# A change to a kernel

A Trainium2 kernel in Tile. Each change is traced through the code before it is run; then its result is given, and at the end why.

## The inputs

From the reference program:

~~~python
D_MODEL = 1024
BATCH = 1
SEQ = 1024
DEPTH = 1
GRID_W = 64
CTX_LEN = 256
HEAD_DIM = 64
W_SC = D_MODEL // 4
W_NA = D_MODEL // 2
NA_HEADS = W_NA // HEAD_DIM
W_CF = D_MODEL // 4
D_MIX = W_SC + W_NA + W_CF
SC_K = 3
CF_K = 31
NA_ROWS = 8
NA_COLS = 16
NORM_EPS = 1e-6
LN_EPS = 1e-5
PROJ_SIZES = [W_SC] * 4 + [W_NA] * 4 + [W_CF] * 3
PROJ_SPLITS = [int(s) for s in np.cumsum(PROJ_SIZES)[:-1]]
D_PROJ = int(sum(PROJ_SIZES))
_first_inputs = first_inputs
_narrow_inputs = first_inputs
A_HEADS = 4
A_HEAD_DIM = 64
A_WIDTH = A_HEADS * A_HEAD_DIM
IDX_HEADS = 4
IDX_DIM = 64
TOPK_MAX = 256
B_GROUPS = 4
B_WIDTH = 256
B_GROUP_DIM = B_WIDTH // B_GROUPS
CHUNK = 128
C_HEADS = 4
C_HEAD_DIM = 32
C_V_DIM = 2 * C_HEAD_DIM
C_WIDTH = C_HEADS * C_V_DIM
N_BRANCH = 3
D_FF = 4 * D_MODEL
Q_BLOCK = 128
EPS = 1e-6
NEG = -1e30
N_IN = sum(IN_SIZES)
_first_inputs_2 = second_inputs
_narrow_inputs_2 = second_inputs
BRANCH_WIDTH = 512
ATTN_HEADS = 8
ATTN_KV_HEADS = 2
WINDOW = 128
def setup_inputs(seed=0):
    out = dict(first_inputs(seed))
    for name, value in second_inputs(seed + 1).items():
        if name != "x":
            out[name + "_2"] = value
    for name, value in third_inputs(seed + 2).items():
        if name != "x":
            out[name + "_3"] = value
    return out
def setup_inputs(seed=0):
    import zlib
    import numpy as np
    out = dict(_drawn_inputs(seed))
    spreads = {}
    factors = {'ctx': 8.0, 'c_ctx': 8.0, 'diff_lambda_2': 26.744, 'attn_sinks_3': 6.074, 'ssd_D_3': 7.962}
    for name, (base, spread) in spreads.items():
        noise = np.random.default_rng([zlib.crc32(name.encode()), seed]).standard_normal(out[name].shape)
        drawn = base * np.exp(spread * noise) if base else spread * noise
        out[name] = __import__('jax').numpy.asarray(drawn.astype(out[name].dtype))
    for name, factor in factors.items():
        out[name] = (out[name] * factor).astype(out[name].dtype)
    return out
~~~

## The kernel

This version passes the check below. Parts that the changes do not touch are left out, as marked.

~~~python
# ... lines 1 to 3 stand in the diff
import concourse.tile as tile
from concourse import mybir
F32 = mybir.dt.float32
F32R = mybir.dt.float32r
I32 = mybir.dt.int32
BF16 = mybir.dt.bfloat16
F16 = mybir.dt.float16
AF = mybir.ActivationFunctionType
OP = mybir.AluOpType
PSUM = bass.MemoryType.PSUM
X = mybir.AxisListType.X
T = 1024
D = 1024
H = 512
NEG = -1e30
NT = 37
LATER_CONV = 3000
LATER_TOPK = 6000
# ... lines 22 to 29 stand in the diff
    def __init__(self):
        self.parts, self.at, self.n = [], {}, 0
    def add(self, name, a):
        assert a.shape[0] == 128 and a.ndim == 2, (name, a.shape)
        self.at[name] = (self.n, a.shape[1])
        self.parts.append(a)
        self.n += a.shape[1]
    def vec(self, name, v):
        self.add(name, v.reshape(-1, 128).T)
    def array(self):
        return np.ascontiguousarray(np.concatenate(self.parts, axis=1))
def blocks(w, kt, cols):
    kk, nn = w.shape
    g = kk // (128 * kt)
    b = nn // cols
    a = w.reshape(g, kt, 128, b, cols).transpose(3, 0, 2, 1, 4)
    return np.ascontiguousarray(a.reshape(b * g, 128, kt * cols))
def mblocks(w, mt):
    kk, nn = w.shape
    kt = kk // 128
    b = nn // (128 * mt)
    a = w.reshape(kt, 128, b, mt, 128).transpose(2, 1, 3, 0, 4)
    return np.ascontiguousarray(a.reshape(b, 128, mt * kt * 128))
def const_pack():
    p = Pack()
    i = np.arange(128)
    f = np.float32
    p.add("ident", np.eye(128, dtype=f))
    p.add("ones2", (i[:, None] // 64 == np.arange(2)[None]).astype(f))
    p.add("ones", np.ones((128, 1), f))
    rel = i[:, None] + 128 - np.arange(256)[None]
# ... lines 61 to 91 left out
def lay_out(inp):
# ... lines 93 to 122 left out
    p.add("kn", rep(g["attn_k_norm_3"][0]))
# ... lines 124 to 169 left out
class Kernel:
    def __init__(self, ctx, tc, A, prm, row, cst):
# ... lines 172 to 178 left out
        self.ps = pool("ps", 3, space=PSUM)
        self.pt = pool("pt", 2, space=PSUM)
        self.po = pool("po", 1, space=PSUM)
        self.sp = None
        self.filler = None
# ... lines 184 to 190 left out
    def smalls(self):
        with self.tc.tile_pool(name=self.name("small"), bufs=1) as self.sp:
            yield
    @contextmanager
    def later(self, n):
        self.tc.cur_priority += n
        yield
# ... lines 198 to 201 left out
    def t(self, dt=F32, shape=(128, 1024), name="t"):
        return self.tp.tile(list(shape), dt, tag="t", name=self.name(name))
    def half(self, dt=F32, n=H, name="h"):
        return self.hp.tile([128, n], dt, tag="h", name=self.name(name))
    def small(self, n, dt=F32, name="s", tag=None, bufs=None):
        kw = {} if bufs is None else {"bufs": bufs}
# ... lines 208 to 227 left out
    def p(self, name, i=None, n=1):
        o, w = self.prm_at[name]
        return self.prm[:, o:o + w] if i is None else self.prm[:, o + i:o + i + n]
# ... lines 231 to 244 left out
    def in_order(self, ins):
        if self.last_load is not None:
# ... lines 247 to 253 left out
    def prefetch(self, *srcs):
        for src in srcs:
            if str(src) not in [key for key, _ in self.loaded]:
                self.loaded.append((str(src), self.load(src)))
# ... lines 258 to 269 left out
    def mm3_steps(self, ps, lh, ll, rh, rl, n):
        mm = self.nc.tensor.matmul
        for k in range(n):
            mm(ps, lh(k), rh(k), start=(k == 0), stop=False)
            mm(ps, ll(k), rh(k), start=False, stop=False)
            mm(ps, lh(k), rl(k), start=False, stop=(k == n - 1))
            yield
    def mm3(self, *args):
        for _ in self.mm3_steps(*args):
            pass
    def dense_steps(self, srcs, act, kt, epi, lead=0, halves=(0, 1), beside=None):
        mt = 8 // kt
        m0 = 0
        for i0 in ([0] if lead else []) + list(range(lead, len(srcs))):
            grp = range(0, lead) if (lead and i0 == 0) else [i0]
            ws = [self.weights(srcs[i]) for i in grp]
            self.prefetch(*srcs[grp[-1] + 1:grp[-1] + 1 + AHEAD])
            for i in grp:
                if beside is not None:
                    beside(i)
            for hf in halves:
                for j, (wh, wl) in enumerate(ws):
                    for m in range(mt):
                        ps = self.bank(self.acc)
                        sl = lambda w: (lambda k: w[:, (m * kt + k) * 128:(m * kt + k + 1) * 128])
                        yield from self.mm3_steps(ps, sl(wh), sl(wl), lambda k: act[k][hf][:, :H],
                                                  lambda k: act[k][hf][:, H:], kt)
                        epi(m0 + j * mt + m, hf, ps)
            m0 += mt * len(ws)
    def dense(self, *args, **kw):
        for _ in self.dense_steps(*args, **kw):
            pass
    def fill(self, n=1):
        for _ in range(n):
# ... lines 304 to 309 stand in the diff
            w = lambda i: (lambda k: ws[k // 4][i][:, (k % 4) * 256:(k % 4 + 1) * 256])
            for tt in range(ntok // 2):
                ps = self.bank(self.acc)
                for j in range(2):
                    tk = tt * 2 + j
                    self.mm3(ps[:, j * 256:(j + 1) * 256], lambda k: lhs(k, tk)[0], lambda k: lhs(k, tk)[1], w(0), w(1), 8)
                epi(g, tt, ps)
    def toks(self, act):
        def f(k, tk):
            a = act[k][tk // 4]
            o = (tk % 4) * 128
            return a[:, o:o + 128], a[:, H + o:H + o + 128]
        return f
    def acts(self, n, halves=(0, 1)):
        return [{hf: self.t(F32R, name="act") for hf in halves} for _ in range(n)]
    def split_into(self, slot, src, o=0, he="act", le="pool"):
        n = src.shape[1]
        self.split(src, slot[:, o:o + n], slot[:, H + o:H + o + n], he, le)
    def rsqrt(self, out, v, n):
        nc = self.nc
        y = self.small(n, name="rsy", tag=f"rsy{n}", bufs=2)
        a = self.small(n, name="rsa", tag=f"rsa{n}", bufs=2)
        nc.vector.tensor_scalar(y.bitcast(I32), v.bitcast(I32), 1, None, op0=OP.logical_shift_right)
        nc.vector.tensor_scalar(y.bitcast(I32), y.bitcast(I32), -1.0, 1597463007.0, op0=OP.mult, op1=OP.add)
        for i in range(3):
            nc.vector.tensor_tensor(a, y, v, OP.mult)
            nc.vector.scalar_tensor_tensor(a, a, -0.5, y, op0=OP.mult, op1=OP.mult)
            nc.vector.scalar_tensor_tensor(out if i == 2 else y, a, 1.5, y, op0=OP.add, op1=OP.mult)
    def colsum(self, cols, rhs=None):
        rhs = self.c("ones") if rhs is None else rhs
        w = rhs.shape[1]
        ps = self.bank(self.ps)
# ... lines 342 to 345 left out
    def rstd(self, cols, scale, eps, rhs=None):
        ps = self.colsum(cols, rhs)
        n = ps.shape[1]
        v = self.small(n, name="var", tag=f"var{n}", bufs=2)
        self.nc.vector.tensor_scalar(v, ps, scale, eps, op0=OP.mult, op1=OP.add)
# ... lines 351 to 354 left out
        ps = self.bank(pool or self.ps)
# ... lines 356 to 361 left out
    def silu2(self, out, src, tmp):
        nc = self.nc
        nc.scalar.activation(tmp, src, AF.Tanh, scale=0.5)
        nc.vector.scalar_tensor_tensor(out, tmp, 1.0, src, op0=OP.add, op1=OP.mult)
def pipeline(n, stages):
    for t in range(n + len(stages) - 1):
        for s, f in enumerate(stages):
            if f is not None and 0 <= t - s < n:
                f(t - s)
class SumSq:
    def __init__(self, k):
        self.k, self.a, self.slot = k, {}, None
    def add(self, key, src, scale=None):
        k = self.k
        sq = k.half(name="sq")
        if scale is None:
            k.nc.scalar.activation(sq, src, AF.Square)
        else:
            k.nc.scalar.activation(sq, src, AF.Square, scale=scale)
        if key in self.a:
            k.nc.vector.tensor_tensor(self.a[key], self.a[key], sq, OP.add)
        else:
            if self.slot is None:
# ... lines 385 to 387 left out
def hs(hf):
    return slice(hf * H, (hf + 1) * H)
def taps(s):
    return slice(max(0, -s), T - max(0, s)), slice(max(0, s), T + min(0, s))
def block1(k, x_out):
# ... lines 393 to 409 left out
    k.silu2(sc, cc, tt)
# ... lines 411 to 422 left out
    def mod_columns(part, rows):
        ps = k.bank(k.pt)
        for j in range(2):
            r = k.half(name="mrow")[:4]
# ... lines 427 to 446 left out
        r, _ = k.rstd(k.tiles4(ss.a[hf]), 1.0 / D, 1e-6)
# ... lines 448 to 464 left out
    W = A["w1"]
# ... lines 466 to 469 left out
    for f in range(2):
# ... lines 471 to 473 left out
        def epi(m, hf, ps, p=p, u=u, zg=zg):
            if m == 0:
                nc.scalar.activation(p[:, hs(hf)], ps, AF.Copy, scale=0.5)
            elif m == 1:
                t = k.half()
                nc.scalar.activation(t, ps, AF.Tanh, scale=0.5)
                nc.vector.scalar_tensor_tensor(u[:, hs(hf)], t, 1.0, p[:, hs(hf)],
                                               op0=OP.add, op1=OP.mult)
            else:
                t = k.half()
                k.silu2(zg[:, hs(hf)], ps, t)
        k.dense([W[20 + f], W[22 + f], W[24 + f]], act, 8, epi, lead=3 if f == 0 else 0)
        sg_cf.append(zg)
        up.append(u)
# ... lines 488 to 493 left out
    r, _ = k.rstd([[sq[i // 4][:, (i % 4) * 256 + tt * 128:(i % 4) * 256 + tt * 128 + 128] for i in range(8)]
                   for tt in range(2)], 1.0 / D, 1e-6)
    R = k.bcast(r)[:, :256]
    cact = []
    for i in range(2):
        hh, hl = k.t(F32R, name="ch"), k.t(F32R, name="cl")
        for j in range(4):
            m = i * 4 + j
            s = slice(j * 256, (j + 1) * 256)
            u = k.half(name="cu")[:, :256]
# ... lines 504 to 507 left out
            cact.append((hh[:, s], hl[:, s]))
    conv = []
    w0 = k.prm_at["conv_cf"][0]
    with k.later(LATER_CONV):
        for f in range(2):
# ... lines 513 to 519 left out
            conv.append(a)
    for f in range(2):
        zh = k.t(name="zh")
        u = k.t(name="su")
        sg = k.t(name="sg")
        def epi(m, hf, ps, f=f, zh=zh, u=u, sg=sg):
            if m == 0:
                nc.scalar.copy(zh[:, hs(hf)], ps)
            elif m == 1:
                nc.vector.tensor_tensor(u[:, hs(hf)], zh[:, hs(hf)], ps, OP.mult)
            elif m == 2:
                k.silu2(sg[:, hs(hf)], ps, k.half())
            else:
                nc.vector.scalar_tensor_tensor(sg[:, hs(hf)], sg[:, hs(hf)], 0.5, ps, op0=OP.mult, op1=OP.mult)
        k.dense([W[0 + f], W[4 + f], W[6 + f], W[2 + f]], act, 8, epi)
# ... lines 535 to 540 left out
        nc.vector.tensor_tensor(y[f], cv, sg, OP.mult)
    for hf in range(2):
# ... lines 543 to 552 left out
        r, _ = k.rstd([[sq[f][:, j * 128:(j + 1) * 128] for f in range(2)] for j in range(4)], 1.0 / 256, 1e-5)
        R = k.bcast(r)
        for f in range(2):
            nc.vector.scalar_tensor_tensor(conv[f][:, s], conv[f][:, s], k.p("ln_cf_g", f), R, op0=OP.mult, op1=OP.mult)
            nc.gpsimd.tensor_scalar(conv[f][:, s], conv[f][:, s], k.p("ln_cf_b", f), 0.0, op0=OP.add, op1=OP.add)
            k.silu2(conv[f][:, s], conv[f][:, s], up[f][:, s])
# ... lines 559 to 563 left out
    k.dense_tok([A["w1v"][i] for i in range(4)],
                lambda i, tk: [a[:, tk * 128:(tk + 1) * 128] for a in cact[i]], epi_vc, ntok=2)
    kk = [k.t(F32R, name="k") for _ in range(8)]
    kc2 = [k.half(F32R, name="kc") for _ in range(4)]
# ... lines 568 to 572 left out
    for m in range(4):
        wh, wl = k.weights(W[12 + m])
        sl = lambda w: (lambda i: w[:, i * 128:(i + 1) * 128])
        for hf in range(2):
# ... lines 577 to 580 left out
        ps = k.bank(k.acc)
# ... lines 582 to 585 left out
    def epi_v(g, tt, ps):
        st = k.half(name="vst")
        nc.scalar.copy(st, ps)
        nc.sync.dma_start(vd[2 * tt:2 * tt + 2, :, g * 256:(g + 1) * 256].rearrange("a p n -> p a n"),
                          st.rearrange("p (a n) -> p a n", a=2))
# ... lines 591 to 593 left out
    def epi_q(m, hf, ps):
        for c in range(2):
            o = qr[2 * hf + c].rearrange("p (cb m r c) -> p cb m r c", cb=2, m=4, r=8)[:, :, m]
            nc.scalar.activation(o, ps.rearrange("p (r cb c) -> p cb r c", r=8, cb=4)[:, 2 * c:2 * c + 2, ::-1, ::-1], AF.Copy, scale=0.125)
    rows2 = [k.bank(k.ps) for _ in range(2)]
    k.dense([W[8 + m] for m in range(4)], act, 8, epi_q, beside=lambda i: mod_rows(2, i, rows2))
    def g_dense(*ms, **kw):
        def epi_g(m, hf, ps):
            k.silu2(y[2 + ms[m]][:, hs(hf)], ps, k.half())
        k.dense([W[16 + m] for m in ms], act, 8, epi_g, **kw)
# ... lines 604 to 616 left out
    masks, qs, st = {}, {}, {}
    def na_load(i):
# ... lines 619 to 642 left out
        st[i] = dict(h=h, rh=rh, cb=cb, tile_i=tile_i, b=b, nr=nr, r0=NA_R0[rh], c0=NA_C0[cb], C=NA_C[cb], n=n)
    def na_scores(i):
        z = st[i]
        h, nr, r0, c0, C, n = (z[v] for v in ("h", "nr", "r0", "c0", "C", "n"))
        z["bm"] = k.half(n=512, name="bm")
# ... lines 648 to 655 left out
    def na_softmax(i):
        z = st[i]
# ... lines 658 to 670 left out
    def na_values(i):
        z = st.pop(i)
# ... lines 673 to 676 left out
        for s in range(3):
            w = min(4, nr - 4 * s) * C
            nc.tensor.transpose(pa[:w, s * 128:(s + 1) * 128], P[:, s * 4 * C:s * 4 * C + w], k.c("ident"))
            chunks.append((w, s, vr[cb, r0 // 4 + s][:w, h * 64:(h + 1) * 64]))
        for s in range(2):
            nc.tensor.transpose(pb[:, s * 128:(s + 1) * 128], P[:, n + s * 128:n + (s + 1) * 128], k.c("ident"))
            chunks.append((128, 4 + s, vc[:, s * 512 + h * 64:s * 512 + (h + 1) * 64]))
# ... lines 684 to 692 left out
        if hh == 0:
            na_o[0] = k.bank(k.po)[:, :128]
# ... lines 695 to 702 left out
    pipeline(64, [na_load, None, na_scores, na_softmax, na_values])
# ... lines 704 to 708 left out
    def load_x(m):
        x.append(k.t(name="x1"))
        k.in_order(nc.sync.dma_start(x[m], A["xT"][m]))
    def epi_o(hf):
        def f(m, _, ps):
            nc.vector.scalar_tensor_tensor(x[m][:, hs(hf)], ps, mod[:, 16 + m, 0:1], x[m][:, hs(hf)],
                                           op0=OP.mult, op1=OP.add)
            x_out(m, hf, x[m])
        return f
    for hf in range(2):
        k.dense([A["w1o"][m] for m in range(8)], ya, 8, epi_o(hf), halves=(hf,),
# ... lines 720 to 725 left out
class Renorm:
    def __init__(self, k, g1, g2=None, early=0):
# ... lines 728 to 731 left out
        if g2 is not None:
# ... lines 733 to 736 left out
    def add(self, m, hf, x):
        self.s1.add(hf, x[:, hs(hf)])
        if self.g2 is not None:
            self.s2.add(hf, x[:, hs(hf)], scale=self.g1[:, m:m + 1])
    def finish(self, hf, x):
        k, nc = self.k, self.k.nc
        if self.g2 is None:
# ... lines 744 to 755 left out
        if hf:
            for _ in range(self.n_early):
                self.early.append(k.t(name="early"))
# ... lines 759 to 765 left out
        if self.g2 is not None:
# ... lines 767 to 771 left out
    def __call__(self, m, hf, x):
        if m is None:
# ... lines 774 to 776 left out
def merge(k, act, gates, branch, y, kt, merged):
# ... lines 778 to 780 left out
    for m in range(8):
# ... lines 782 to 784 left out
        if first:
            merged.append(k.t(name="mg"))
        sl = lambda w, o=0: (lambda i: w[:, (o + i) * 128:(o + i + 1) * 128])
        for hf in range(2):
# ... lines 789 to 793 left out
            tg = k.half(name="tg")
            nc.scalar.activation(tg, ps, AF.Tanh, scale=0.5)
            if first:
                nc.vector.scalar_tensor_tensor(merged[m][:, hs(hf)], tg, 1.0, pu, op0=OP.add, op1=OP.mult)
            else:
                nc.vector.scalar_tensor_tensor(tg, tg, 1.0, pu, op0=OP.add, op1=OP.mult)
                nc.gpsimd.tensor_tensor(merged[m][:, hs(hf)], merged[m][:, hs(hf)], tg, OP.add)
def transposed(k, P, n, evac, put):
    nc = k.nc
    out = []
    for b0 in range(0, n // 128, 4):
        nb = min(4, n // 128 - b0)
        pt = k.bank(k.pt)
        for j in range(nb):
            nc.tensor.transpose(pt[:, j * 128:(j + 1) * 128], P[:, (b0 + j) * 128:(b0 + j + 1) * 128], k.c("ident"))
        PT = k.half(name="PT")
        if evac(b0 // 4) == "act":
            nc.scalar.copy(PT[:, :nb * 128], pt[:, :nb * 128])
        else:
            nc.vector.tensor_copy(PT[:, :nb * 128], pt[:, :nb * 128])
        out.append((b0, nb, PT))
    for b0, nb, PT in out:
        for j in range(nb):
            put(b0 + j, PT[:, j * 128:(j + 1) * 128])
def block2(k, act, xs, x_out):
    nc, A = k.nc, k.A
    W = A["w2"]
    dn = [k.dp.tile([2, 256, T], F32, name=n) for n in ("dq", "dk")]
    def epi_c(m, hf, ps):
        f, side = divmod(m, 2)
        h, l = k.half(F32R, name="ch"), k.half(F32R, name="cl")
        nc.scalar.copy(h, ps)
# ... lines 826 to 832 stand in the diff
    k.dense_tok([A["w2v"][2 + i] for i in range(2)], k.toks(act), epi_cv)
    val = lambda v, tk, h: v[tk // 4][:, (tk % 4) * 256 + h * 64:(tk % 4) * 256 + (h + 1) * 64]
    k.load_rows()
    causalr = k.small(128, F32R, name="causalr")
    nc.vector.tensor_copy(causalr, k.r("causal"))
    lt = k.small(4, name="lam")
    junk = k.small(32, name="junk")
    lq = k.r("lam")
    for j in range(2):
        nc.vector.tensor_tensor_reduce(junk, lq[:, 64 * j:64 * j + 32], lq[:, 64 * j + 32:64 * j + 64], 1.0, 0.0,
                                       op0=OP.mult, op1=OP.add, accum_out=lt[:, j:j + 1])
    nc.scalar.activation(lt[:, 0:2], lt[:, 0:2], AF.Exp)
    nc.vector.scalar_tensor_tensor(lt[:, 2:3], lt[:, 1:2], 0.2, lt[:, 0:1], op0=OP.subtract, op1=OP.subtract)
    yc = [k.t(name="yc") for _ in range(2)]
    stack, st = {}, {}
    SC = 32 ** -0.5
    def d_load(n):
        h, i = divmod(n, 8)
        if i == 0:
            for cm in range(2):
                for side in range(2):
                    a = stack[h, cm, side] = k.t(F32R, name="stack")
                    src = dn[side]
                    row = (2 * h + cm) * 32
                    dup, part = [0, 2], [256 * T, 2]
                    o = [[T, 32], [1, T]]
                    for j in range(2):
                        nc.sync.dma_start(a[j * 64:(j + 1) * 64].bitcast(F32),
                                          bass.AP(tensor=src.tensor, offset=src.offset + row * T + (j * 256 * T if side else 0),
                                                  ap=[dup if side else part] + o))
    def d_scores(n):
        h, i = divmod(n, 8)
        w = (i + 1) * 128
        z = st[n] = dict(S=[])
        for cm in range(2):
            q, kk = stack[h, cm, 0], stack[h, cm, 1]
            k.fill(D_FILL)
            for c in range((w + H - 1) // H):
# ... lines 871 to 876 left out
                z["S"].append((cm, c, m, ps))
    def d_softmax(n):
        h, i = divmod(n, 8)
        w = (i + 1) * 128
        z = st[n]
        nch = len(z["S"]) // 2
        s = k.small(16, name="dst", tag="dst", bufs=4)
        E = z["E"] = [k.t(name="e") for _ in range(2)]
        for cm in range(2):
# ... lines 886 to 893 left out
            for c in range(nch):
                _, _, m, ps = z["S"][cm * nch + c]
                nc.scalar.activation(E[cm][:, c * H:c * H + m], ps[:, :m], AF.Exp, bias=s[:, 12 + cm:13 + cm], scale=SC,
# ... lines 897 to 903 left out
    def d_values(n):
# ... lines 905 to 907 left out
        o = k.bank(k.po)[r, :128]
        def put(c, pt):
            nc.tensor.matmul(o, val(cv, c, h), pt, start=(c == 0), stop=(c == i))
        transposed(k, st.pop(n)["E"][0], (i + 1) * 128, lambda b: "act", put)
        nc.scalar.copy(yc[pr][r, i * 128:(i + 1) * 128], o)
    iq, ikw = [], []
    def i_steps(m):
        if m == 2:
            ikw.append(k.t(name="ikw"))
        else:
            iq.extend(k.t(F32R, name="iq") for _ in range(2))
        def epi(_, hf, ps):
            if m == 2:
                nc.scalar.copy(ikw[0][:, hs(hf)], ps)
                return
            for hh in range(2):
                r, o = slice(hh * 64, hh * 64 + 64), slice(64 - hh * 64, 128 - hh * 64)
                a = iq[2 * m + hh][:, hs(hf)]
                nc.scalar.copy(a[r], ps[r])
                nc.vector.tensor_tensor(a[o], ps[r], a[r].bitcast(F32), OP.subtract)
        yield from k.dense_steps([W[m]], act, 8, epi)
    ikhl, ikts = [], []
    iw = k.small(32, name="iw")
    def i_keys():
        ikt = k.half(name="ikt")
        ikts.append(ikt)
        mv = k.small(16, name="mv")
        st = k.small(48, name="st")
        for b in range(2):
            pt = k.bank(k.pt)
            for j in range(4):
                t0 = (b * 4 + j) * 128
                nc.tensor.transpose(pt[:, j * 128:(j + 1) * 128], ikw[0][:, t0:t0 + 128], k.c("ident"))
            v = pt.rearrange("p (j n) -> p j n", j=4)
            nc.vector.tensor_copy(ikt[:, b * 256:(b + 1) * 256].rearrange("p (j n) -> p j n", j=4), v[:, :, :64])
            nc.vector.tensor_scalar(iw[:, b * 16:(b + 1) * 16].rearrange("p (j n) -> p j n", j=4), v[:, :, 64:68], 0.5, None,
                                    op0=OP.mult)
        for j in range(8):
            nc.vector.bn_stats(st[:, 6 * j:6 * j + 6], ikt[:, 64 * j:64 * j + 64])
            nc.vector.bn_aggr(mv[:, 2 * j:2 * j + 2], st[:, 6 * j:6 * j + 6])
        var = k.small(8, name="ivar")
        nc.vector.tensor_scalar(var, mv.rearrange("p (j v) -> p j v", v=2)[:, :, 1], 1e-6, None, op0=OP.add)
        rs = k.small(8, name="irs")
        k.rsqrt(rs, var, 8)
        for j in range(8):
            nc.vector.tensor_scalar(ikt[:, 64 * j:64 * j + 64], ikt[:, 64 * j:64 * j + 64], mv[:, 2 * j:2 * j + 1], rs[:, j:j + 1],
                                    op0=OP.subtract, op1=OP.mult)
        i3 = ikt.rearrange("p (j n) -> p j n", j=8)
        nc.vector.tensor_tensor(i3, i3, k.r("ikg").unsqueeze(1).to_broadcast([128, 8, 64]), OP.mult)
        nc.vector.tensor_tensor(i3, i3, k.r("ikb").unsqueeze(1).to_broadcast([128, 8, 64]), OP.add)
    def i_split():
        ikt = ikts[0]
        ikh, ikl = (k.t(F32R, name=n) for n in ("ikh", "ikl"))
        ikhl.extend((ikh, ikl))
        for b in range(2):
            pt = k.bank(k.pt)
            for j in range(4):
                nc.tensor.transpose(pt[:64, j * 128:(j + 1) * 128], ikt[:, (b * 4 + j) * 64:(b * 4 + j + 1) * 64], k.c("ident"))
            for r in (slice(0, 64), slice(64, 128)):
# ... lines 967 to 972 stand in the diff
                i_keys()
            elif m == 0:
                i_split()
# ... lines 976 to 985 stand in the diff
    head_norm(k, yc, g08, 1.0 / 64, lambda pr, hf, u: k.split_into(ycs[pr][hf], u))
    uu, vv = ([k.t(name=n) for _ in range(2)] for n in ("uu", "vv"))
    def epi_uv(m, hf, ps):
        a = k.half(name="ge")
        nc.scalar.activation(a, ps, AF.Square)
        nc.vector.tensor_scalar(a, a, 0.044715, 1.0, op0=OP.mult, op1=OP.add)
        nc.vector.tensor_tensor(a, a, ps, OP.mult)
        nc.scalar.activation(a, a, AF.Tanh, scale=0.7978845608028654)
        nc.vector.scalar_tensor_tensor((uu, vv)[m // 2][m % 2][:, hs(hf)], a, 1.0, ps, op0=OP.add, op1=OP.mult)
    k.dense([W[11 + i] for i in range(4)], act, 8, epi_uv)
    ws = k.half(name="ws")
    w3 = ws.rearrange("p (g t) -> p g t", g=4)
    nc.gpsimd.tensor_tensor(w3, k.r("sguw").rearrange("p (g t) -> p g t", g=4),
                            k.c("tri").unsqueeze(1).to_broadcast([128, 4, 128]), OP.mult)
    vn = [k.t(name="vn") for _ in range(2)]
    mv = k.small(16, name="smv", tag="s16")
    st = k.small(48, name="sst", tag="s48")
    for tt in range(4):
        pt = k.bank(k.pt)
        for j in range(2):
            for f in range(2):
                t0 = (tt * 2 + j) * 128
                nc.tensor.transpose(pt[:, j * 256 + f * 128:j * 256 + (f + 1) * 128], vv[f][:, t0:t0 + 128], k.c("ident"))
        nc.scalar.activation(vn[tt // 2][:, hs(tt % 2)], pt, AF.Copy, scale=0.5)
    for j in range(8):
        nc.vector.bn_stats(st[:, 6 * j:6 * j + 6], vn[j // 4][:, (j % 4) * 256:(j % 4 + 1) * 256])
        nc.vector.bn_aggr(mv[:, 2 * j:2 * j + 2], st[:, 6 * j:6 * j + 6])
    var = k.small(8, name="svar", tag="s8")
    nc.vector.tensor_scalar(var, mv.rearrange("p (j v) -> p j v", v=2)[:, :, 1], 1e-6, None, op0=OP.add)
    rs = k.small(8, name="srs", tag="s8")
    k.rsqrt(rs, var, 8)
# ... lines 1017 to 1024 left out
    for i in range(2, 8):
        w = (i + 1) * 128
        s = score[i] = score[2][:, 384:1024] if i == 4 else k.half(name="score") if i == 3 else k.t(name="score")
        for c0 in range(0, w, H):
            n = min(H, w - c0)
            for h in range(4):
# ... lines 1031 to 1033 left out
                rl = k.half(name="rl")
                nc.scalar.activation(rl[:, :n], ps[:, :n], AF.Relu, scale=0.125)
# ... lines 1036 to 1040 left out
        nc.gpsimd.affine_select(s[:, w - 128:w], s[:, w - 128:w], pattern=[[-1, 128]], compare_op=OP.is_ge, fill=-3e38,
                                base=0, channel_multiplier=1)
    ks = [k.t(BF16, (128, 2048), name="keep"), score[7].bitcast(BF16)]
    jk, kh, eq_ = (k.half(BF16, 1024, name=n) for n in ("jk", "kh", "eq"))
    cum_ = k.half(F16, 1024, name="cum")
# ... lines 1046 to 1089 left out
    for hf in range(2):
        for pr in range(2):
# ... lines 1092 to 1097 left out
            u = k.half(name="sg")
# ... lines 1099 to 1103 left out
    merge(k, act, [W[31 + i] for i in range(8)], [A["w2b"][4 + i] for i in range(2)], ycs, 2, merged)
    merge(k, act, [W[23 + i] for i in range(8)], [A["w2b"][2 + i] for i in range(2)], ybs, 2, merged)
# ... lines 1106 to 1110 left out
    aqk, st = {}, {}
    a_item = lambda n: (n // 8, (0, 1, 7, 6, 5, 4, 3, 2)[n % 8])
    def a_load(n):
# ... lines 1114 to 1117 left out
        def epi_a(m, hf, ps):
            nc.scalar.activation(qk[m][:, hs(hf)], ps, AF.Copy, scale=(0.125, 1.0)[m])
        k.dense([W[3 + pr], W[5 + pr]], act, 8, epi_a)
    def a_scores(n):
# ... lines 1122 to 1124 left out
        z = st[n] = dict(S=[])
        for c in range((w + H - 1) // H):
            m = min(H, w - c * H)
            for hh in range(2):
# ... lines 1129 to 1131 left out
                z["S"].append((c, hh, m, ps))
    def a_softmax(n):
        pr, i = a_item(n)
        w = (i + 1) * 128
        z = st[n]
# ... lines 1137 to 1139 left out
        for c, hh, m, ps in z["S"]:
# ... lines 1141 to 1153 left out
    def a_values(n):
        pr, i = a_item(n)
        P = st.pop(n)["P"]
        o = k.bank(k.po)[:, :128]
# ... lines 1158 to 1164 left out
    pipeline(16, [a_load, a_scores, a_softmax, a_values])
    merge(k, act, [W[15 + i] for i in range(8)], [A["w2b"][i] for i in range(2)], yas, 2, merged)
# ... lines 1167 to 1170 left out
    for c in range(8):
        fa = k.acts(4)
        def epi1(m, hf, ps, fa=fa):
            r = k.half(name="relu")
# ... lines 1175 to 1177 left out
        k.dense([A["wf1"][4 * c + i] for i in range(4)], h2, 8, epi1, lead=3 if c == 0 else 0)
        src = [A["wf2"][4 * c + i] for i in range(4)]
        if c < 7:
            def epi2(m, hf, ps):
                nc.vector.tensor_tensor(x[m][:, hs(hf)], x[m][:, hs(hf)], ps, OP.add)
            k.dense(src, fa, 4, epi2)
        else:
            for hf in range(2):
# ... lines 1186 to 1188 left out
                k.dense(src, fa, 4, epi3, halves=(hf,))
                x_out(None, hf, x)
    return x
def head_norm(k, ys, g, scale, put, eps=1e-6):
# ... lines 1193 to 1195 left out
    for i, hf in parts:
        sq = k.half(name="hsq")
        nc.scalar.activation(sq, ys[i][:, hs(hf)], AF.Square)
        cols += k.tiles4(sq)
    r, _ = k.rstd(cols, scale, eps, rhs=k.c("ones2"))
    for j, (i, hf) in enumerate(parts):
        rb = k.half(name="rb")
# ... lines 1203 to 1213 left out
def out_phase(k, merged, w, x, x_out):
    nc = k.nc
    ms = k.acts(8)
    for hf in range(2):
        for m in range(8):
            k.split_into(ms[m][hf], merged[m][:, hs(hf)], le="pool" if m % 2 else "dve")
    for hf in range(2):
        def epi(m, _, ps, hf=hf):
            nc.vector.scalar_tensor_tensor(x[m][:, hs(hf)], ps, 0.5, x[m][:, hs(hf)], op0=OP.mult, op1=OP.add)
            x_out(m, hf, x[m])
        k.dense([w[m] for m in range(8)], ms, 8, epi, halves=(hf,))
        x_out(None, hf, x)
def block3(k, act, xs, early, out):
    nc, A = k.nc, k.A
    W = A["w3"]
# ... lines 1229 to 1232 left out
    def decays():
# ... lines 1234 to 1240 left out
        nc.scalar.activation(e[R8], e[R8], AF.Exp, scale=-1.0)
# ... lines 1242 to 1285 left out
    k.dense([W[0]] + [W[1 + f] for f in order], act, 8, epi_x, lead=3)
    R, tm = dec["R"], dec["tm"]
    sz = [k.t(name="sz") for _ in range(4)]
    def epi_z(m, hf, ps):
        k.silu2(sz[m][:, hs(hf)], ps, sz[m][:, hs(hf)])
    for a in sz:
        nc.gpsimd.memset(a[:, 0:1], 0.0)
    with k.later(LATER_SZ):
        k.dense([W[9 + i] for i in range(4)], act, 8, epi_z)
    v3 = lambda a, n: a.rearrange("p (h n) -> p h n", n=n)
    st = {}
    def s_load(n):
        c, g = divmod(n, 2)
        tk = slice(c * 128, (c + 1) * 128)
        col = lambda o: tm[:, c * 96 + o + 4 * g:c * 96 + o + 4 * g + 4]
        pt = k.bank(k.pt)
        for j in range(2):
            nc.tensor.transpose(pt[:, j * 128:(j + 1) * 128], xb[2 * g + j][:, tk], k.c("ident"))
        nc.tensor.transpose(pt[:, 256:384], xb[4 + g][:, tk], k.c("ident"))
        xt, ee = k.t(name="xt"), k.t(name="ee")
        pa, pc = k.bank(k.ps), k.bank(k.ps)
        st[n] = dict(xd=xt[:, 0:256], xw=xt[:, 256:512], bt=xt[:, 512:640], S=xt[:, 640:896], last=xt[:, 896:900],
                     mt=ee[:, :H], cp=ee[:, H:], pa=pa, pc=pc)
        z = st[n]
# ... lines 1310 to 1312 left out
        for h in range(4):
            nc.tensor.matmul(pa[:, h * 128:(h + 1) * 128], k.c("ident")[:8, 4 * g + h:4 * g + h + 1].to_broadcast([8, 128]),
                             R[0:8, tk], start=True, stop=True)
        nc.tensor.matmul(pc[:, :128], xb[4 + g][:, tk], xb[6 + g][:, tk], start=True, stop=True)
# ... lines 1317 to 1320 left out
    def s_weigh(n):
        c, g = divmod(n, 2)
        z = st[n]
        tk = slice(c * 128, (c + 1) * 128)
        nc.vector.tensor_tensor(v3(z["mt"], 128), v3(z["mt"], 128), z["pc"][:, :128].unsqueeze(1).to_broadcast([128, 4, 128]), OP.mult)
        if c:
            nc.scalar.copy(z["last"], v3(z["cp"], 128)[:, :, 127])
            nc.gpsimd.tensor_tensor(v3(z["cp"], 128), v3(z["cp"], 128), xb[6 + g][:, tk].unsqueeze(1).to_broadcast([128, 4, 128]), OP.mult)
    def s_out(n):
        c, g = divmod(n, 2)
        z = st[n]
        S = st[n - 2]["S"] if c else None
        tk = slice(c * 128, (c + 1) * 128)
        po = k.bank(k.po)
        for h in range(4):
            o = po[(h % 2) * 64:(h % 2 + 1) * 64, (h // 2) * 128:(h // 2 + 1) * 128]
# ... lines 1337 to 1347 left out
        for j in range(2):
            f = 2 * g + j
            nc.vector.scalar_tensor_tensor(xb[f][:, tk], xb[f][:, tk], k.p("ssd_D", f), po[:, j * 128:(j + 1) * 128],
                                           op0=OP.mult, op1=OP.add)
    pipeline(16, [s_load, s_weigh, s_out])
    yc = [xb[f] for f in range(4)]
    for hf in range(2):
# ... lines 1355 to 1357 left out
    for hf in range(2):
        for g in range(2):
            sq = [k.half(name="gsq") for _ in range(2)]
# ... lines 1361 to 1363 left out
    r, _ = k.rstd(cols, 1.0 / 256, 1e-6)
    for hf in range(2):
# ... lines 1366 to 1374 left out
    G = [{}, {}]
    c3 = lambda a: a.rearrange("p (c t) -> p c t", t=64)
    hd = lambda hh: slice(hh * 64, (hh + 1) * 64)
    def g_qk(pr):
        z = G[pr]
        z["q"], z["k"] = k.t(name="gq"), k.t(name="gk")
        def epi_g(m, hf, ps):
            nc.scalar.activation(z["qk"[m]][:, hs(hf)], ps, AF.Copy, scale=(0.125, 1.0)[m])
        k.dense([W[23 + pr], W[25 + pr]], act, 8, epi_g)
# ... lines 1384 to 1389 left out
    def g_decays(pr):
# ... lines 1391 to 1393 left out
        for hf in range(2):
            ps = k.bank(k.ps)
            nc.tensor.matmul(ps, wup[:, pr * 128:(pr + 1) * 128], gd[:16, hs(hf)], start=True, stop=True)
            e = k.half(name="lse")
            nc.scalar.activation(e, ps, AF.Abs, bias=b)
            nc.scalar.activation(e, e, AF.Exp, scale=-1.0)
# ... lines 1400 to 1407 left out
        nc.scalar.activation(rst, bc, AF.Exp, scale=1.0 / 16)
        nc.scalar.activation(bc, bc, AF.Exp, scale=-1.0 / 16)
        nc.scalar.activation(ls, ls, AF.Exp, scale=1.0 / 16)
# ... lines 1411 to 1431 left out
    def g_scores(pr, tt):
# ... lines 1433 to 1435 left out
        tk = slice(tt * 128, (tt + 1) * 128)
        at = z["at"][tt % 2]
        pa = k.bank(k.ps)
        for hh in range(2):
            nc.tensor.matmul(pa[:, hh * 128:(hh + 1) * 128], z["ki"][:, tk], z["qz"][hh][:, tk], start=True, stop=True)
# ... lines 1441 to 1443 left out
        for cc in range(2):
# ... lines 1445 to 1452 left out
            if S is None:
# ... lines 1454 to 1456 left out
            z["S"].append(S2)
    def g_out(pr, tt):
        z = G[pr]
        tk = slice(tt * 128, (tt + 1) * 128)
        po = k.bank(k.po)
        for hh in range(2):
            oh = po[:, hh * 128:(hh + 1) * 128]
            inter = [cc for cc in range(2) if z["S"][2 * tt + cc] is not None]
# ... lines 1465 to 1468 left out
        for hh in range(2):
            (nc.scalar.copy if hh else nc.vector.tensor_copy)(z["o"][hh][:, tk], po[:, hh * 128:(hh + 1) * 128])
    def g_norm(pr):
        z = G[pr]
        cols = []
        for hh in range(2):
            for hf in range(2):
                sq = k.half(name="osq")
                nc.scalar.activation(sq, z["o"][hh][:, hs(hf)], AF.Square)
                cols += k.tiles4(sq)
        r, _ = k.rstd(cols, 1.0 / 128, 1e-6)
# ... lines 1480 to 1486 left out
    def gg_dense(i):
        gg.append(k.t(name="gg"))
        def epi(m, hf, ps):
            k.silu2(gg[i][:, hs(hf)], ps, gg[i][:, hs(hf)])
        k.dense([W[27 + i]], act, 8, epi)
# ... lines 1492 to 1498 left out
    for pr in range(2):
        if pr:
            g_prep(1)
        for t in range(9):
            if t < 8:
                g_scores(pr, t)
            if t in (2, 5):
                gg_dense(2 * pr + t // 3)
            if t:
                g_out(pr, t - 1)
        g_norm(pr)
    yb = G[0]["o"] + G[1]["o"]
    ang = k.t(name="ang")
    co, si = k.t(name="cos"), k.t(name="sin")
    ni = k.t(I32, name="posi")
    pos = A["pos"]
    k.in_order(nc.sync.dma_start(ni, bass.AP(tensor=pos.tensor, offset=pos.offset, ap=[[0, 128], [1, T]])))
    nc.vector.tensor_copy(ang, ni)
    nc.vector.tensor_scalar(ang, ang, k.c("invf"), None, op0=OP.mult)
    nf = ni.bitcast(F32)
    for out_, quarter in ((si, 0.0), (co, 0.25)):
        nc.vector.tensor_scalar(nf, ang, 1.0 / (2 * np.pi), quarter, op0=OP.mult, op1=OP.add)
        nc.vector.tensor_scalar(nf, nf, 12582912.0, -12582912.0, op0=OP.add, op1=OP.add)
        nc.vector.scalar_tensor_tensor(out_, nf, -6.28125, ang, op0=OP.mult, op1=OP.add)
        nc.vector.scalar_tensor_tensor(out_, nf, -TWO_PI_2, out_, op0=OP.mult, op1=OP.add)
        nc.vector.scalar_tensor_tensor(out_, nf, -TWO_PI_3, out_, op0=OP.mult, op1=OP.add)
        if quarter:
            nc.vector.tensor_scalar(out_, out_, float(np.float32(np.pi / 2)), None, op0=OP.add)
        nc.vector.tensor_scalar(out_, out_, PI_BELOW, -PI_BELOW, op0=OP.min, op1=OP.max)
        nc.scalar.activation(out_, out_, AF.Sin)
    g8 = k.small(1, name="g8")
# ... lines 1530 to 1541 stand in the diff
        nc.vector.scalar_tensor_tensor(raw, raw, g, B, op0=OP.mult, op1=OP.mult)
        s = hs(hf)
        for b in range(4):
            i, o = (slice(32 * j, 32 * j + 32) for j in (b, b ^ 1))
# ... lines 1546 to 1558 stand in the diff
    vt = k.t(name="vt")
    for b2 in range(2):
        pt = k.bank(k.pt)
# ... lines 1562 to 1580 stand in the diff
        z = st[i] = dict(S=[])
        for hh in range(2):
            ps = k.sbank()
            kx = (kn if hh == g else ks)[hd(hh), k0:k0 + w]
            for j in range(2):
                nc.tensor.matmul(ps[:, j * 256:j * 256 + w], q[2 * g + j][hd(hh), n * 128:(n + 1) * 128], kx, start=True, stop=True)
            z["S"].append(ps)
    def w_softmax(i):
        g, n = divmod(i, 8)
        w = 128 if n == 0 else 256
        z = st[i]
        band = k.c("band")[:, 256 - w:]
        sink = sinks[:, 4 * g:4 * g + 4]
        mx = k.small(16, name="wmx", bufs=4)
        sm = k.small(8, name="wsm", bufs=4)
        z["P"] = [k.half(name="P") for _ in range(2)]
        part = lambda h: z["P"][h % 2][:, (h // 2) * 256:(h // 2) * 256 + w]
        for h in range(4):
            nc.vector.tensor_tensor_reduce(part(h), z["S"][h % 2][:, (h // 2) * 256:(h // 2) * 256 + w], band, 1.0, sink[:, h:h + 1],
                                           op0=OP.add, op1=OP.max, accum_out=mx[:, h:h + 1])
        nc.vector.tensor_scalar(mx[:, 4:8], mx[:, 0:4], -1.0, None, op0=OP.mult)
        nc.vector.tensor_tensor(mx[:, 8:12], sink, mx[:, 4:8], OP.add)
        for h in range(4):
            nc.scalar.activation(part(h), part(h), AF.Exp, bias=mx[:, 4 + h:5 + h], accum_out=sm[:, h:h + 1])
        nc.scalar.activation(mx[:, 8:12], mx[:, 8:12], AF.Exp)
        nc.vector.tensor_tensor(sm[:, 4:8], sm[:, 0:4], mx[:, 8:12], OP.add)
        nc.vector.reciprocal(sm[:, 0:4], sm[:, 4:8])
        for h in range(4):
            nc.vector.tensor_scalar(part(h), part(h), sm[:, h:h + 1], None, op0=OP.mult)
    def w_values(i):
        g, n = divmod(i, 8)
        nb = 1 if n == 0 else 2
        w = nb * 128
        P = st.pop(i)["P"]
        po = k.bank(k.po)
        for j in range(2):
            pt = k.bank(k.pt)
            for hh in range(2):
                for b2 in range(nb):
                    nc.tensor.transpose(pt[:, (hh * nb + b2) * 128:(hh * nb + b2 + 1) * 128],
# ... lines 1621 to 1626 stand in the diff
                    nc.tensor.matmul(po[hd(hh), j * 128:(j + 1) * 128], vt[:, tb * 128 + g * 64:tb * 128 + (g + 1) * 64],
# ... lines 1628 to 1644 stand in the diff
                k.in_order(nc.sync.dma_start(y[f], ycd[f]))
        ys = k.acts(4)
        for hf in range(2):
            for m in range(4):
                k.split_into(ys[m][hf], y[m][:, hs(hf)])
        merge(k, act, gate(b), wb(b), ys, 4, merged)
    x = project_out(k, merged, A["w3o"], xs, None)
    def done(m, hf, xm):
        if m is not None:
            nc.sync.dma_start(out[m][:, hs(hf)], xm[:, hs(hf)])
    out_phase(k, merged, A["w3o"], x, done)
TWO_PI_2 = float(np.float32(np.round((2 * np.pi - 6.28125) * 2.0 ** 21) / 2.0 ** 21))
TWO_PI_3 = float(np.float32(2 * np.pi - 6.28125 - TWO_PI_2))
PI_BELOW = 3.1415925
def program(tc, A, prm, row, cst, out):
    with ExitStack() as ctx:
        k = Kernel(ctx, tc, A, prm, row, cst)
        k.load_consts()
        r1 = Renorm(k, k.p("final_g"), k.p("attn_norm_g"))
        with k.smalls():
            block1(k, r1)
        r2 = Renorm(k, k.p("final2"), k.p("norm3"), early=3)
        with k.smalls():
            block2(k, r1.act, r1.xs, r2)
        with k.smalls():
            block3(k, r2.act, r2.xs, r2.early, out)
def kernel(**inputs):
    import concourse.bacc as bacc
    from concourse.bass_utils import run_bass_kernel_spmd
    arrays, prm, row, cst = lay_out(inputs)
    nc = bacc.Bacc("TRN2", target_bir_lowering=False, num_devices=1)
# ... lines 1676 to 1682 left out
~~~

## The check

Each version is built for the chip and then run in the instruction-level simulator with its race detector on. The run must end, and the outputs must be finite and agree with the reference within bounds. A version can fail by a data race, a semaphore race, a deadlock, NaN or inf, wrong values, a read of memory that it has not written, or a refusal by the build. The simulator fills memory that was never written with NaN and refuses most reads of bytes that still belong to an earlier tile. Tile gives a tile its slot at its first write; tiles of one tag take their slots in the order in which the code first writes them, while other ready work may be reordered; a deadlock over slots is found when the kernel is built. The race detector takes semaphore waits and drains, with what follows from them, as order. Queue order serves between TensorE's matmuls and transposes, except in the row-tile case below; on another engine it does not order a compute instruction's write after an earlier compute instruction's read, whatever the distance. It also counts as data races, when nothing orders them, two engines on one PSUM bank and 32-partition quadrant, reads included; two matmuls from different row tiles of one tiling mode into one bank and quadrant; and two Pool instructions in which different Q7 cores both read or both write the same 16 partitions, the cores being counted from each operand's start partition. A wait on an engine's compute instruction covers its earlier compute instructions. Most reads of SBUF or PSUM bytes last written under another tensor's name are refused, padding included.

## Change 1, to the kernel above

~~~diff
--- before.py
+++ after.py
@@ -1,3 +1,4 @@
+import itertools
 from contextlib import ExitStack, contextmanager
 import numpy as np
 import concourse.bass as bass
@@ -22,8 +23,12 @@
 LATER_SPILL = 300
 LATER_SZ = 400
 AHEAD = 1
+W_FILL = (2, 1, 1)
 G_AT = ()
-D_START = 4
+D_START = 0
+D_START2 = -1
+D_LAG = 0
+D_EARLY = 3
 D_FILL = 1
 ADA_LE = ["dve", "pool"] * 4
 class Pack:
@@ -304,6 +309,9 @@
             if self.filler is None or next(self.filler, self) is self:
                 self.filler = None
                 return
+    def drain(self):
+        while self.filler is not None:
+            self.fill()
     def dense_tok(self, srcs, lhs, epi, ntok=8):
         for g in range(len(srcs) // 2):
             ws = [self.weights(srcs[2 * g + i]) for i in range(2)]
@@ -826,7 +834,7 @@
         nc.vector.tensor_tensor(l, ps, h.bitcast(F32), OP.subtract)
         for part, a in enumerate((h, l)):
             nc.sync.dma_start(dn[side][part, f * 128:(f + 1) * 128, hs(hf)], a.bitcast(F32))
-    k.dense([W[7], W[9], W[8], W[10]], act, 8, epi_c, lead=3)
+    k.dense([W[7], W[9]], act, 8, epi_c, lead=2)
     cv = [k.t(name="cv") for _ in range(2)]
     def epi_cv(g, tt, ps):
         nc.scalar.copy(cv[tt // 2][:, (tt % 2) * H:(tt % 2 + 1) * H], ps)
@@ -967,6 +975,8 @@
                 nc.scalar.copy(ikh[r, hs(b)], pt[:64])
                 nc.vector.tensor_tensor(ikl[r, hs(b)], pt[:64], ikh[:64, hs(b)].bitcast(F32), OP.subtract)
     def fillers():
+        yield from k.dense_steps([W[8], W[10]], act, 8, lambda m, hf, ps: epi_c(m + 2, hf, ps))
+    def fillers2():
         for m in (2, 0, 1):
             yield from i_steps(m)
             if m == 2:
@@ -976,10 +986,14 @@
     def d_start(n):
         if n == D_START:
             k.filler = fillers()
-    pipeline(32, [d_load, None, None, d_start, d_scores, d_softmax, d_values])
-    for _ in k.filler or ():
-        pass
-    k.filler = None
+        elif n == 13:
+            k.drain()
+        elif n == D_START2:
+            k.filler = fillers2()
+    pipeline(32, [d_start] + [None] * D_LAG + [d_load] + [None] * D_EARLY + [d_scores, d_softmax, d_values])
+    if D_START2 < 0:
+        k.filler = fillers2()
+    k.drain()
     g08 = k.small(1, name="g08")
     nc.vector.tensor_scalar(g08, k.p("subln"), 0.8, None, op0=OP.mult)
     ycs = k.acts(2)
@@ -1530,12 +1544,14 @@
     nc.vector.tensor_scalar(g8, k.p("qn"), 0.125, None, op0=OP.mult)
     sinks = k.small(8, name="sinks")
     k.in_order(nc.sync.dma_start(sinks, A["sinks"]))
-    def rope(dst, hf, ps, g):
+    def rope_steps(dst, hf, ps, g):
         raw, sq = k.half(name="raw"), k.half(name="qsq")
         nc.scalar.copy(raw, ps)
         nc.scalar.activation(sq, ps, AF.Square)
+        yield
         r, _ = k.rstd(k.tiles4(sq), 1.0 / 64, 1e-6, rhs=k.c("ones2"))
         nc.vector.tensor_copy(sq.rearrange("p (a b) -> p a b", b=64), r.unsqueeze(2).to_broadcast([128, 8, 64]))
+        yield
         B = k.bank(k.ps)
         for j in range(4):
             nc.tensor.matmul(B[:, j * 128:(j + 1) * 128], sq[:, j * 128:(j + 1) * 128], k.c("ident"), start=True, stop=True)
@@ -1546,13 +1562,19 @@
             (nc.vector if b < 2 else nc.gpsimd).tensor_tensor(dst[o, s], raw[i], si[i, s], OP.mult)
         nc.gpsimd.tensor_tensor(sq, raw, co[:, s], OP.mult)
         nc.vector.tensor_tensor(dst[:, s], dst[:, s], sq, OP.add)
+    ropes = []
+    def turn(new=None):
+        ropes[:] = [r for r in ropes if next(r, r) is not r]
+        if new is not None:
+            next(new)
+            ropes.append(new)
     kn, vf = k.t(name="kn"), k.t(name="vf")
     def epi_kv(m, hf, ps):
-        if m == 0:
-            rope(kn, hf, ps, k.p("kn"))
-        else:
+        turn(rope_steps(kn, hf, ps, k.p("kn")) if m == 0 else None)
+        if m:
             nc.scalar.copy(vf[:, hs(hf)], ps)
     k.dense([W[17], W[18]], act, 8, epi_kv)
+    turn()
     ks = k.t(name="ks")
     nc.scalar.copy(ks[:64], kn[64:])
     nc.vector.tensor_copy(ks[64:], kn[:64])
@@ -1562,19 +1584,35 @@
         for j in range(4):
             nc.tensor.transpose(pt[:, j * 128:(j + 1) * 128], vf[:, (b2 * 4 + j) * 128:(b2 * 4 + j + 1) * 128], k.c("ident"))
         nc.scalar.copy(vt[:, hs(b2)], pt)
-    q, sg, st = [], [], {}
-    def q_dense(i):
+    q, st = [], {}
+    def q_steps(i):
         q.append(k.t(name="q"))
-        k.dense([W[13 + i]], act, 8, lambda m, hf, ps: rope(q[i], hf, ps, g8))
-    def sg_dense(i):
-        sg.append(k.t(name="sg"))
-        k.dense([W[19 + i]], act, 8, lambda m, hf, ps: k.silu2(sg[i][:, hs(hf)], ps, sg[i][:, hs(hf)]))
-    fill = {3: (q_dense, 2), 5: (q_dense, 3), 8: (sg_dense, 2), 10: (sg_dense, 3)}
+        yield from k.dense_steps([W[13 + i]], act, 8, lambda m, hf, ps: turn(rope_steps(q[i], hf, ps, g8)))
+    yw, ready = [], []
+    def sg_steps(i):
+        def epi(m, hf, ps):
+            turn()
+            t = k.half(name="sg")
+            k.silu2(t, ps, t)
+            y = yw[i][:, hs(hf)]
+            nc.gpsimd.tensor_tensor(y, y, t, OP.mult)
+        yield from k.dense_steps([W[19 + i]], act, 8, epi)
+    def fillers():
+        yield from q_steps(2)
+        yield from q_steps(3)
+        for _ in range(2):
+            turn()
+            yield
+        ready.append(1)
+        for i in range(4):
+            yield from sg_steps(i)
     def w_scores(i):
-        if i in fill:
-            f, j = fill[i]
-            f(j)
         g, n = divmod(i, 8)
+        k.fill(W_FILL[0])
+        if n == 0:
+            while g and not ready:
+                k.fill()
+            yw.extend(k.t(name="yw") for _ in range(2))
         nb = 1 if n == 0 else 2
         w = nb * 128
         k0 = (n - nb + 1) * 128
@@ -1621,6 +1659,7 @@
                                         P[hh][:, j * 256 + b2 * 128:j * 256 + (b2 + 1) * 128], k.c("ident"))
             PT = k.half(name="PT")
             nc.scalar.copy(PT[:, :2 * w], pt[:, :2 * w])
+            k.fill(W_FILL[1 + j])
             for hh in range(2):
                 for b2 in range(nb):
                     tb = n - nb + 1 + b2
@@ -1628,17 +1667,18 @@
                                      PT[:, (hh * nb + b2) * 128:(hh * nb + b2 + 1) * 128], start=(b2 == 0), stop=(b2 == nb - 1))
         tk = slice(n * 128, (n + 1) * 128)
         for j in range(2):
-            y = sg[2 * g + j][:, tk]
-            nc.vector.scalar_tensor_tensor(y, po[:, j * 128:(j + 1) * 128], 0.5, y, op0=OP.mult, op1=OP.mult)
-    q_dense(0)
-    q_dense(1)
-    sg_dense(0)
-    sg_dense(1)
+            nc.scalar.activation(yw[2 * g + j][:, tk], po[:, j * 128:(j + 1) * 128], AF.Copy, scale=0.5)
+    k.filler = itertools.chain(q_steps(0), q_steps(1))
+    k.drain()
+    turn()
+    turn()
+    k.filler = fillers()
     pipeline(16, [w_scores, w_softmax, w_values])
+    k.drain()
     merged = []
     gate = lambda b: [W[31 + 8 * b + i] for i in range(8)]
     wb = lambda b: [A["w3b"][4 * b + i] for i in range(4)]
-    for b, y in ((1, yb), (0, sg), (2, None)):
+    for b, y in ((1, yb), (0, yw), (2, None)):
         if y is None:
             y = [k.t(name="yc") for _ in range(4)]
             for f in range(4):
~~~

### Trace

1. Hunks in order.
 - Imports and constants: `itertools`, `W_FILL = (2, 1, 1)`, `D_START = 0`, `D_START2 = -1`, `D_LAG = 0`, `D_EARLY = 3`.
 - `drain()`: loops `fill()` until `filler` is None.
 - block2 dense: `[W[7], W[9]]`, lead 2. DRAM tiles `dn`, tag "h", `acc` banks.
 - block2 fillers: W[8] and W[10] move into `fillers`; the index work moves to `fillers2`, with tag "t" tiles `iq`, `ikw`, `ikh`, `ikl`.
 - block2 pipeline: a new first stage, a drain at 13, `fillers2` after the loop.
 - `rope` becomes the generator `rope_steps`, advanced by `turn`. Tag "h" `raw` and `sq`, `ps` banks.
 - block3 window attention: q[2], q[3] and the four gates become fillers; `sg` tiles give way to `yw`; fills in `w_scores` and `w_values`; a gate multiply on Pool.

2. Generator ends. `fill` clears the filler when `next(self.filler, self) is self`. The fillers yield None, never the Kernel, so only exhaustion ends `drain`. `itertools.chain` behaves likewise. No endless Python loop comes from here.

3. First dense in block2: with lead=2 the loop runs over `[0] + list(range(2, 2))`, so one group holds W[7] and W[9], giving m = 0 and 1. `divmod(m, 2)` gives f=0, sides 0 and 1: rows 0 to 127 of both `dn` tiles. The filler calls `epi_c(m + 2, hf, ps)` with m = 0, 1, giving f=1, sides 0 and 1, rows 128 to 255. All four blocks are covered.

4. Are rows read before they are written? Stages are d_start 0, d_load 1, three None, d_scores 5, d_softmax 6, d_values 7. `d_load(0)` at t=1 reads rows 0 to 63; `d_load(8)` at t=9 reads rows 64 to 127. Both lie in f=0 and were written before the pipeline. `d_load(16)` at t=17 needs rows 128 to 191. The filler starts at t=0; `d_scores` n=0..7 (t=5..12) give 16 fills out of 32 yields; at t=13 `elif n == 13: k.drain()` issues the rest. 13 precedes 17, so the writes stand first in program order, where Tile's dependency tracking sees them. Closed by the drain line.

5. The filler's DRAM writes follow reads of other rows of the same tile. Even if tracked as one region, the writes wait for stack loads, which depend on nothing written later. No cycle, and no common bytes.

6. Load-to-score distance: formerly load at stage 0 and scores at 4, now 1 and 5. The number of live stacks is unchanged. `iq`, `ikw`, `ikh` and `ikl` (7 tag "t" tiles) no longer sit beside the stacks and E tiles, so pressure on `NT = 37` falls there. With `D_START2 = -1` no n matches, and `if D_START2 < 0` installs `fillers2` once, before its tiles are used by the scores. Its m order 2, 0, 1 is untouched.

7. Does `rope_steps` finish before its output is read? A new rope runs to its first yield; one turn reaches the second yield, another ends it.
 - kn: m=0 hf0 starts A; m=0 hf1 advances A and starts B; m=1 hf0 ends A and advances B; m=1 hf1 ends B. `ks` copies `kn` afterwards.
 - q0, q1: after `k.drain()` the last rope needs two turns, and two `turn()` lines stand there.
 - q2, q3: `for _ in range(2): turn()` follows q3's last epilogue, before `ready.append(1)`.
 `r` is consumed before the second yield, so the bufs=2 scratch does not cross turns; only `raw` and `sq` do.

8. Counting fills. One dense gives 16 yields (8 k, two halves), with the epilogue on the next resumption. q2 and q3 take yields 1 to 32; the two turns are yields 33 and 34; `ready` is set on fill 35. Fills per trip: t=0 and 1 give 2 each, later trips 4. After t=7 the count is 28. In `w_scores(8)`, 29 and 30 run, then `while g and not ready` runs 31 to 35. Only then are `q[2]` and `q[3]` read. Closed.

9. Could a gate multiply run before `yw` is written? sg0's epilogue for hf0 is fill 43. After t=8 the count is 37, after t=9 it is 41, so 43 falls in `w_scores(10)`. At t=9 `w_values(7)` was emitted, so `yw[0]` and `yw[1]` have all eight token blocks. sg0 hf1 is fill 51 (t=12), sg1's are 59 and 67, all later. `w_scores` ends at t=15 with count 65; t=16 and 17 add two each, to 69. sg2's first epilogue is fill 75, inside the final `k.drain()`, after `w_values(15)`. No multiply precedes its data. `yw[2]` and `yw[3]` are appended at i=8, before indexing.

10. Values: formerly y = sg · 0.5 · po; now `activation(..., AF.Copy, scale=0.5)` then `y * t`, with t from `silu2`. Same product, one more rounding point at most. ACT may read PSUM; the Pool multiply has only SBUF operands, and po is read by ACT alone. The merge list takes `yw` where it took `sg`.

11. PSUM during interleaving. A paused dense holds one `acc` bank with an open group. Score, transpose and value matmuls go to other tiles, so to other banks; the Trainium skill limits a start flag's clearing to its own bank and written quadrants, so the open sum survives. Only one filler is active, so one dense group is open. In `w_values` the fill stands between PT copy and po matmuls, and each po group starts and stops after it without interruption. `sbank` and the acc pool's size are left out.

12. Slot cycle in `ps` (3 banks)? At `w_scores(t)`, S(t-1) may hold two, assuming sbank draws there. A turn asks for one B bank and one colsum bank. S(t-1) is freed by softmax(t-1), which needs P tiles of tag "h" first written after the new `raw`, `sq`. Those two need only the finished acc bank and free "h" slots. At that point: the older rope's 2, the new rope's 2, P(t-2) 2, P(t-1) 2, about 8. P(t-2) leaves through transposes into two `pt` banks, which need no further "h" tile before P(t-1). The "h" count is left out; block2 keeps `jk`, `kh`, `eq_`, `cum_` and `score[3]` of that tag live together, so a count too small is not shown.

13. Tag "t" in window attention: act 16, yb 4, co and si 2, kn, ks, vt 3, q 4, yw 4: 33 against 37. The old version held the same with sg for yw. q0 and q1 leave after g=0. At the merge, yw replaces sg one for one.

14. Pool neighbours: the new `y * t` is full width and on tiles no rope touches. It starts at partition 0 for every operand, so core and partition agree. All ropes are done by fill 34, the first multiply is at 43. It waits on ACT's yw and DVE's t through Tile.

15. Weighing. The riskiest new access is the `yw` multiply ahead of `w_values`; the count in step 9, which includes the fills of `while g and not ready`, closes it. The `dn` rows are closed by the drain at 13. What remains is slot capacity of tag "h" and the unseen `sbank`, where no fault is shown. Forecast: it passes.

Verdict before the run: it passes the check (chance of passing: 82 in 100).

### Result

The version passed the check.

## Why change 1 passed

A near version read memory that it had not written, or went out of bounds:

~~~text
RuntimeError: Attempt to read data for sbuf tensor q_3659_21930 (id: 2311) accessed memory that's potentially conflicting with
  - gq_3367_20069 (line 208, 
~~~

From that version to this one:

~~~diff
--- before.py
+++ after.py
@@ -1589,5 +1589,5 @@
         q.append(k.t(name="q"))
         yield from k.dense_steps([W[13 + i]], act, 8, lambda m, hf, ps: turn(rope_steps(q[i], hf, ps, g8)))
-    yw = []
+    yw, ready = [], []
     def sg_steps(i):
         def epi(m, hf, ps):
@@ -1604,4 +1604,5 @@
             turn()
             yield
+        ready.append(1)
         for i in range(4):
             yield from sg_steps(i)
@@ -1610,6 +1611,6 @@
         k.fill(W_FILL[0])
         if n == 0:
-            if g:
-                k.fill(34 - 8 * sum(W_FILL))
+            while g and not ready:
+                k.fill()
             yw.extend(k.t(name="yw") for _ in range(2))
         nb = 1 if n == 0 else 2
~~~

The easiest place to break is `w_scores(8)`, the first item with g = 1. It reads `q[2*g+j]`, so q[2] and q[3], columns 0 to 127, which only the filler's `rope_steps` write.

By code order, 28 fills have run after t=7: 2 at t=0, 2 at t=1, then 4 in each of six trips. `k.fill(W_FILL[0])` makes 30. The near version added `34 - 8 * sum(W_FILL)` = 2, reaching 32. It credited eight full trips of 4, but `w_values` lags two stages.

Fill 32 is the last matmul step of q[3]. Its first-half rope starts at fill 25 and writes `dst` only at fill 33, its second half at fill 34. q[2]'s first half was done at fill 25. So the refused `q` tile is likely q[3], read before its first write while the bytes still belonged to `gq`; the message names `q` without an index.

`while g and not ready` replaces the arithmetic. `ready.append(1)` follows the two closing `turn()` calls and is reached on fill 35, so every write to q[2] and q[3] stands earlier in the program. The deciding rule, that a read must follow the tile's write, comes from the message and the stated check.

On a chip. No chip run of this version is shown, and a pass in the simulator leaves that open.

The trace in hindsight. The forecast was right. Step 8 decided it: 28, 30, then fills 31 to 35 until `ready`, with q[2] and q[3] read only afterwards. The near version stops that same count at 32. 

Step 15 ranked the `yw` multiply as riskiest, whereas the near run broke on the `q` read that step 8 had closed. Step 12 rested on left-out lines: it assumed that `sbank` draws on `ps`, and left the "h" count open. Step 13 likewise took 37 as the tag "t" limit from `NT`, the pool line being left out. The pass settles these slot doubts, since a deadlock over slots is found when the kernel is built.

To carry over. When work moves into a generator advanced by counted fills inside a staged pipeline, count the fills actually issued before the first consumer, stage lag and trailing epilogue steps included. A flag set after the last write, with a loop until it is set, removes the dependence on that count.
